# A change to a kernel

A Trainium2 kernel in Tile. Each change is traced through the code before it is run; then its result is given, and at the end why.

## The inputs

From the reference program:

~~~python
D_MODEL = 1024
BATCH = 1
SEQ = 256
DEPTH = 2
CHUNK = 64
GLA_HEADS = 4
GLA_DK = 64
GLA_DV = 128
GLA_RANK = 16
GLA_TAU = 16.0
RET_HEADS = 4
RET_DK = 128
RET_DV = 128
ROPE_BASE = 10000.0
D_FF = 2816
N_EXPERTS = 8
TOP_K = 2
D_FF_EXPERT = 1408
EPS = 1e-6
GLA_QK = GLA_HEADS * GLA_DK
GLA_V = GLA_HEADS * GLA_DV
RET_QK = RET_HEADS * RET_DK
RET_V = RET_HEADS * RET_DV
MIX_WIDTH = GLA_V + RET_V
IN_SPLITS = (GLA_QK, GLA_QK, GLA_V, GLA_V, GLA_RANK, RET_QK, RET_QK, RET_V, RET_V)
IN_WIDTH = sum(IN_SPLITS)
N_DENSE = (DEPTH + 1) // 2
N_MOE = DEPTH // 2
F32 = jnp.float32
GRID_W = 64
CTX_LEN = 256
N_MIXERS = 2
N_A = (DEPTH + 1) // 2
N_B = DEPTH // 2
N_MOD = 9
CONV_DIM = D_MODEL
CONV_W = 3
MLA_HEADS = 8
QK_NOPE = 128
QK_ROPE = 64
QK_HEAD = QK_NOPE + QK_ROPE
V_HEAD = 128
Q_LORA = 256
KV_LORA = 128
QK_SCALE = QK_HEAD ** -0.5
Q_BLOCK = 128
_drawn_inputs = setup_inputs
def setup_inputs(seed=0):
    out = dict(first_inputs(seed))
    for name, value in second_inputs(seed + 1).items():
        if name != "x":
            out[name + "_2"] = value
    return out
def setup_inputs(seed=0):
    import zlib
    import numpy as np
    out = dict(_drawn_inputs(seed))
    spreads = {}
    factors = {'norm_mix_g': 3.217,
     'norm_ffn_g': 2.972,
     'gla_b_alpha': 4.737,
     'gla_norm_g': 8.0,
     'ret_gn_g': 4.397,
     'ret_gn_b': 4.259,
     'ctx_2': 4.111,
     'mla_g_qa_2': 8.0,
     'mla_g_kva_2': 6.75,
     'mla_g_q_2': 8.0,
     'mla_g_k_2': 8.0}
    for name, (base, spread) in spreads.items():
        noise = np.random.default_rng([zlib.crc32(name.encode()), seed]).standard_normal(out[name].shape)
        drawn = base * np.exp(spread * noise) if base else spread * noise
        out[name] = __import__('jax').numpy.asarray(drawn.astype(out[name].dtype))
    for name, factor in factors.items():
        out[name] = (out[name] * factor).astype(out[name].dtype)
    return out
~~~

## The kernel

This version passes the check below. Parts that the changes do not touch are left out, as marked.

~~~python
from contextlib import ExitStack
import numpy as np
import concourse.bass as bass
import concourse.tile as tile
from concourse import mybir
from concourse._compat import with_exitstack
F32 = mybir.dt.float32
F32R = mybir.dt.float32r
I32 = mybir.dt.int32
AF = mybir.ActivationFunctionType
OP = mybir.AluOpType
AX = mybir.AxisListType
D = 1024
KD = 8
TOK = 256
FF = 2816
FE = 1408
NE = 8
EPS = 1e-6
PI = 3.14159265358979323846
C_ID, C_U, C_MF, C_MB, C_LT, C_LS, C_IO, C_P, C_IF = 0, 128, 256, 384, 512, 576, 704, 832, 960
C_RES = 1024
C_ROPE = C_RES
C_DEC = C_ROPE + 512
C_ALL = C_DEC + 4 * 384
# ... lines 26 to 32 stand in the diff
        self.nraw, self.nsplit = nraw, nsplit
        self.units, self.steps, self.deferred, self.behind = [], [], [], []
    def step(self, units, fn, late=False, after=0):
        self.steps.append((len(self.units), len(units), fn, late))
        self.units += units
        self.behind += [after] * len(units)
    def later(self, n, fn):
        self.deferred.append([n, fn])
    def settle(self):
        while self.deferred:
            self.deferred.pop(0)[1]()
    def run(self):
        nc, U = self.nc, self.units
        order = [i for i, u in enumerate(U) if u[1]]
        rank = {u: r for r, u in enumerate(order)}
# ... lines 48 to 51 left out
        for i, u in enumerate(U):
            if self.behind[i]:
                held.append([i, self.behind[i]])
                continue
            seq.append(i)
# ... lines 57 to 61 left out
        def loads():
            while st["load"] < len(U):
# ... lines 64 to 67 left out
                src = U[i][0]
                a, b = src.shape[1], src.shape[2]
                t = self.raw.tile([128, 2048], F32, name="raw")
                v = t[:, :a * b].rearrange("p (a b) -> p a b", a=a)
                nc.sync.dma_start(v, src)
                raws[i] = v
                st["load"] += 1
        def prep(i):
# ... lines 76 to 82 left out
            if layout is not None:
# ... lines 84 to 88 left out
            for pick in (layout[1] if layout is not None else [None]):
                hd, ld, sv = (h, l, v) if pick is None else (pick[0](h), pick[0](l), pick[1](v))
                nc.scalar.copy(hd, sv)
# ... lines 92 to 109 left out
        for a, n, fn, late in self.steps:
# ... lines 111 to 117 left out
            for i in range(a, a + n):
                if U[i][1]:
                    got.append(parts.pop(i))
                else:
                    assert i in raws
                    got.append(raws.pop(i))
# ... lines 124 to 134 left out
            for d in list(self.deferred):
                d[0] -= 1
                if d[0] < 0 and d in self.deferred:
                    self.deferred.remove(d)
                    d[1]()
def kmajor(w, k0, k1, c0, c1):
    return w[k0 * 128:k1 * 128, c0:c1].rearrange("(k p) n -> p k n", p=128)
@with_exitstack
def body(ctx: ExitStack, tc: tile.TileContext, A: dict, out: bass.AP):
    nc = tc.nc
    ps_a = ctx.enter_context(tc.tile_pool(name="psa", bufs=5, space=bass.MemoryType.PSUM))
    ps_m = ctx.enter_context(tc.tile_pool(name="psm", bufs=1, space=bass.MemoryType.PSUM))
    ps_t = ctx.enter_context(tc.tile_pool(name="pst", bufs=2, space=bass.MemoryType.PSUM))
# ... lines 148 to 154 stand in the diff
    def bank():
        return ps_a.tile([128, 512], F32, name="acc")
    def tbank():
        return ps_t.tile([128, 512], F32, name="tb")
    def T():
        return tmp.tile([128, 512], F32, name="T")
    ident = cst.tile([128, 128], F32, name="ident")
    crow = tmp.tile([8, 128], F32, name="crow", bufs=1)
    nc.scalar.dma_start(crow, A["c"].rearrange("o (n p) -> (o n) p", p=128))
    nc.scalar.dma_start(ident, A["consts"][:, C_ID:C_ID + 128])
    def const(pool, a, b):
        t = pool.tile([128, b - a], F32, name=f"const{a}")
        nc.gpsimd.dma_start(t, A["consts"][:, a:b])
        return t
    ones = cst.tile([128, 128], F32, name="ones")
    nc.vector.memset(ones, 1.0)
    pos = tmp.tile([128, 2], I32, name="pos", bufs=1)
# ... lines 172 to 260 stand in the diff
    def act(units, fn, layout=None, late=False):
# ... lines 262 to 268 stand in the diff
    def do(fn):
        S.step([], fn)
    H = cst.tile([128, KD, 512], F32, name="H")
    accs = cst.tile([128, 512], F32, name="accs")
    def rsqrt_ops(ms, n):
        y = tmp.tile([128, 32], F32, name="rs", bufs=2)[:, :n]
        t = tmp.tile([128, 32], F32, name="rst", bufs=2)[:, :n]
        u = tmp.tile([128, 32], F32, name="rsu", bufs=2)[:, :n]
        V = nc.vector
        return y, [
            lambda: V.tensor_scalar(y.bitcast(I32), ms.bitcast(I32), 1, None, op0=OP.logical_shift_right),
            lambda: V.tensor_scalar(y.bitcast(I32), y.bitcast(I32), -1.0, float(0x5f3759df), op0=OP.mult, op1=OP.add),
            lambda: V.tensor_mul(t, y, y),
            lambda: V.tensor_mul(t, t, ms),
            lambda: V.scalar_tensor_tensor(u, t, -10.0 / 3.0, t, op0=OP.add, op1=OP.mult),
            lambda: V.scalar_tensor_tensor(y, u, 5.0, y, op0=OP.add, op1=OP.mult),
            lambda: V.scalar_tensor_tensor(t, y, 9.0 / 64.0, y, op0=OP.mult, op1=OP.mult),
            lambda: V.scalar_tensor_tensor(t, t, -0.1875, ms, op0=OP.mult, op1=OP.mult),
            lambda: V.scalar_tensor_tensor(y, t, 0.5625, y, op0=OP.add, op1=OP.mult),
# ... lines 288 to 293 left out
    def mean_sq(parts, scale):
        ms = tmp.tile([128, 32], F32, name="ms", bufs=2)
        k = 0
        for p in parts:
            n = p.shape[1]
            nc.vector.tensor_scalar(ms[:, k:k + n], p, scale, EPS, op0=OP.mult, op1=OP.add)
            k += n
        return rsqrt(ms[:, :k], k)
    def bcast(dst, cols):
        for i, c in enumerate(cols):
            nc.tensor.transpose(dst[:, i * 128:(i + 1) * 128], c, ident)
    class Stat:
        def __init__(self, off):
            self.off = off
            self.s = slice(off, off + TOK)
            self.pend = self.R = None
        def add(self, m):
            src = H[:, m, self.s]
            if m == 0:
                nc.scalar.activation(accs[:, self.s], src, AF.Square)
                return
            sq = T()[:, :TOK]
            nc.scalar.activation(sq, src, AF.Square)
            if self.pend is not None:
# ... lines 318 to 322 left out
        def mm(self):
            self.p = tbank()
            self.sums(self.p, 0, [accs[:, self.s], self.pend])
        def sums(self, p, b0, src):
            src = [x for x in src if x is not None]
            for j, t_ in enumerate(src):
                for t in range(2):
                    mm(p[:, blk(b0 + t)], t_[:, blk(t)], ones, start=(j == 0 and t == 0 and b0 == 0),
                       stop=(j == len(src) - 1), skip_group_check=True)
        def rs_ops(self):
            ms = tmp.tile([128, 32], F32, name="ms", bufs=2)
            self.r, ops = rsqrt_ops(ms[:, :2], 2)
            src = self.p.rearrange("p (t c) -> p t c", c=128)[:, :2, 0]
            return [lambda: nc.vector.tensor_scalar(ms[:, :2], src, 1.0 / D, EPS, op0=OP.mult, op1=OP.add)] + ops
# ... lines 337 to 339 left out
        def spread(self):
            self.R = tbank()
            bcast(self.R, [self.r[:, t:t + 1].to_broadcast([128, 128]) for t in range(2)])
        def done(self):
            pass
        def modulate(self, hi, lo, a, b):
            def finish(m, t):
                v = T()[:, :TOK]
                nc.scalar.activation(hi[:, m, self.s], t, AF.Identity, scale=a[:, m:m + 1], bias=b[:, m:m + 1])
                if m % 2 == 0:
                    nc.vector.tensor_scalar(v, t, a[:, m:m + 1], b[:, m:m + 1], op0=OP.mult, op1=OP.add)
                else:
                    nc.scalar.activation(v, t, AF.Identity, scale=a[:, m:m + 1], bias=b[:, m:m + 1])
                nc.vector.tensor_sub(lo[:, m, self.s], v, hi[:, m, self.s].bitcast(F32))
            ts = []
            for m in range(KD):
                t = T()[:, :TOK]
                nc.vector.tensor_mul(t, H[:, m, self.s], self.R[:, :TOK])
                ts.append(t)
                if m == 0:
                    finish(0, t)
                    yield 0
                elif m > 1:
                    finish(m - 1, ts[m - 1])
                    yield m - 1
            finish(KD - 1, ts[KD - 1])
            yield KD - 1
    class Final(Stat):
        def __init__(self):
            super().__init__(0)
            self.acc2 = cst.tile([128, TOK], F32, name="acc2")
            self.sq, self.n = [], 0
        def add(self, m):
            for scale in (1.0, vc("final_g", m)):
                sq = T()[:, :TOK]
                nc.scalar.activation(sq, H[:, m, self.s], AF.Square, scale=scale)
                self.sq.append(sq)
        def take(self):
            if self.n == 0 and self.sq:
                self.p = tbank()
            for i, sq in enumerate(self.sq):
                for t in range(2):
                    mm(self.p[:, blk(i % 2 * 2 + t)], sq[:, blk(t)], ones, start=(self.n == 0), stop=True,
                       skip_group_check=True)
                    self.n += 1
            self.sq = []
        def mm(self):
            self.take()
        def rs(self):
            v = self.p.rearrange("p (t c) -> p t c", c=128)[:, :, 0]
            ms = tmp.tile([128, 32], F32, name="ms", bufs=2)
            nc.vector.tensor_scalar(ms[:, 0:2], v[:, 0:2], 1.0 / D, EPS, op0=OP.mult, op1=OP.add)
            nc.vector.tensor_scalar(ms[:, 2:4], v[:, 2:4], 1.0 / D, None, op0=OP.mult)
            nc.vector.scalar_tensor_tensor(ms[:, 2:4], ms[:, 0:2], EPS, ms[:, 2:4], op0=OP.mult, op1=OP.add)
            self.r = rsqrt(ms[:, 0:4], 4)
        def spread(self):
            self.R = tbank()
            bcast(self.R, [self.r[:, i:i + 1].to_broadcast([128, 128]) for i in (2, 3, 0, 1)])
            nc.scalar.copy(self.acc2, self.R[:, TOK:])
        def modulate(self, hi, lo, a, b):
            ag = cst.tile([128, KD], F32, name="A_final")
            nc.vector.tensor_mul(ag, a, vc("final_g", 0, KD))
# ... lines 402 to 415 left out
        mm(o, whi, xhi, start=first, stop=False, skip_group_check=True)
        mm(o, whi, xlo, start=False, stop=False, skip_group_check=True)
        mm(o, wlo, xhi, start=False, stop=last, skip_group_check=True)
    def dot_x(o, xhi, xlo, whi, wlo, first, last):
        mm(o, xhi, whi, start=first, stop=False, skip_group_check=True)
        mm(o, xhi, wlo, start=False, stop=False, skip_group_check=True)
        mm(o, xlo, whi, start=False, stop=last, skip_group_check=True)
# ... lines 423 to 429 left out
    def out_proj(st, w, nk, T_, resid, k0=0, split=False, hook=None, between=None, kouter=False, late=False):
# ... lines 431 to 434 left out
        if True:
            for cg, gi in order:
# ... lines 437 to 439 left out
                def fn(part, cg=cg, gi=gi, ka=ka, kb=kb, hold=hold, sp=sp, last=(gi == len(kg) - 1)):
# ... lines 441 to 445 left out
                    def run(o, j, s, first):
                        for k in range(ka, kb):
                            dot_w(o, whi[:, k - ka, blk(j)], wlo[:, k - ka, blk(j)], ghi[:, k, s], glo[:, k, s],
                                  first=(k == 0 and first), last=(k == nk - 1))
# ... lines 450 to 477 left out
    def swiglu(st, T_, nff, w1, w3, w2, resid, entry, gp, hook=None):
# ... lines 479 to 488 left out
        for pt in range(nparts):
            f0 = pt * nh
            for c0 in range(f0, f0 + nh, 2):
# ... lines 492 to 495 left out
                if c0 == 0:
                    def fn(p1, p3, n=n):
                        st["g"] = gp()
                        nh_ = T_ // TOK
                        B = [[bank() for _ in range(2)] for _ in range(nh_)]
                        def mm_half(h, kcs):
                            for kc in kcs:
                                for i, (whi, wlo) in enumerate((p1, p3)):
                                    for j in range(n):
                                        dot_w(B[h][i][:, half(j)], whi[:, kc, blk(j)], wlo[:, kc, blk(j)],
                                              st["a"][0][:, kc, half(h)], st["a"][1][:, kc, half(h)],
                                              first=(kc == 0 and j == 0), last=(kc == KD - 1))
                        entry(mm_half, lambda h: evac(B[h][0], B[h][1], 0, n, h * TOK, TOK))
# ... lines 509 to 511 left out
                def up(part, nm, hold=hold, n=n):
# ... lines 513 to 515 left out
                    for j in range(n):
                        o = hold[nm][j // per][:, (j % per) * T_:(j % per + 1) * T_]
                        for kc in range(KD):
                            dot_w(o, whi[:, kc, blk(j)], wlo[:, kc, blk(j)], st["a"][0][:, kc], st["a"][1][:, kc],
                                  first=(kc == 0 and j % per == 0), last=(kc == KD - 1))
# ... lines 521 to 571 left out
        def fn(raw):
            for g in range(2):
                p = tbank()
                for j in range(4):
                    nc.tensor.transpose(p[:, blk(j)], raw[:, 0, (g * 4 + j) * 128:(g * 4 + j + 1) * 128], ident)
                (nc.vector.tensor_copy if g else nc.scalar.copy)(
                    H[:, g * 4:g * 4 + 4, off + b * 128:off + b * 128 + 128], p.rearrange("p (j t) -> p j t", j=4))
# ... lines 579 to 604 left out
    def resid_of(gates, stats):
        def resid(m, o, h, last=True):
            g = gates()
            for i in (range(len(g)) if h is None else [h]):
                src = o[:, half(i)] if h is None else o
# ... lines 610 to 614 left out
    def mixer(l, s_in, ab, resid, pre_fill):
        w = A["w_in"][l]
        st, m = {}, {}
        P = {}
# ... lines 619 to 636 left out
        def first(pa, pq):
            ga, q = bank(), bank()
            def mm_half(h, kcs):
                for kc in kcs:
                    ah, al = st["a"][0][:, kc], st["a"][1][:, kc]
                    dot_w(ga[:, 0:256], pa[0][:, kc], pa[1][:, kc], ah, al, first=(kc == 0), last=(kc == KD - 1))
                    for j in range(2):
                        dot_w(q[:, half(j)], pq[0][:, kc, blk(j)], pq[1][:, kc, blk(j)], ah, al,
                              first=(kc == 0 and j == 0), last=(kc == KD - 1))
# ... lines 646 to 651 left out
            def fn(part):
                o = bank()
                for j in range(2):
                    for k in range(KD):
                        dot_w(o[:, half(j)], part[0][:, k, blk(j)], part[1][:, k, blk(j)],
                              st["a"][0][:, k], st["a"][1][:, k], first=(k == 0 and j == 0), last=(k == KD - 1))
                fn_out(o)
            act([kmajor(w, 0, KD, c0, c0 + 256)], fn)
        def stat_x(c0, fn_out, *mid):
            hold = {}
            def mk(u):
                def fn(part):
                    whi, wlo = part
                    if u == 0:
                        hold[0], hold[1] = bank(), bank()
                    for b in range(2):
                        for k in range(4):
                            kc = 4 * u + k
                            dot_x(hold[b], st["a"][0][:, kc, blk(b)], st["a"][1][:, kc, blk(b)], whi[:, k], wlo[:, k],
                                  first=(kc == 0), last=(kc == KD - 1))
                        if u == 1:
                            fn_out(b, hold[b])
                return fn
# ... lines 675 to 689 left out
        def b_piece():
            b = bank()
            first = True
            for t in range(2):
                for p in range(2):
# ... lines 695 to 697 left out
                    first = False
# ... lines 699 to 721 left out
        def score_piece():
            m["S"] = P["p"].tile([128, 1536], F32, name="S")[:, 0:1024].rearrange("p (h t) -> p h t", h=2)
            nc.gpsimd.memset(m["S"], 0.0)
            for kk, qq, mk in (("kf", "qf", C_MF), ("kb", "qb", C_MB)):
                bk = [bank(), bank()]
# ... lines 727 to 737 left out
        def state_piece():
            St = P["p"].tile([128, 3, 2, 128], F32, name="St")
            for n in range(3):
                bk = bank()
# ... lines 742 to 755 left out
        def go_piece():
            m["og"] = P["p"].tile([128, 2, 512], F32, name="og")
            for h in range(2):
                o = bank()
                first = True
                for p in range(2):
                    hd = 2 * p + h
                    for t in range(2):
                        mm(o[:, p * 256 + t * 128:p * 256 + t * 128 + 128], m["gv"][:, t, blk(hd)],
                           m["S"][:, h, blk(p * 2 + t)], start=first, stop=False, skip_group_check=True)
                        first = False
# ... lines 767 to 771 left out
        def head_stats(key, src):
# ... lines 773 to 778 left out
            m[key] = tmp.tile([128, 8], F32, name="hrs", bufs=2)
# ... lines 780 to 789 left out
        def g_norm2():
            st["g"] = a_tiles(P["p"], TOK)
            for i in range(2):
                R = tbank()
# ... lines 794 to 803 left out
            def fn(b, o):
                x = o.rearrange("p (h c) -> p h c", h=4)
                x1, x2 = x[:, :, 0:64], x[:, :, 64:128]
                c = trig[:, 0, b][:, None, :].to_broadcast([128, 4, 64])
                s = trig[:, 1, b][:, None, :].to_broadcast([128, 4, 64])
                ta, tb = T(), T()
                va = ta.rearrange("p (u h c) -> p u h c", u=2, h=4)
                vb = tb.rearrange("p (u h c) -> p u h c", u=2, h=4)
                nc.vector.tensor_mul(va[:, 0], x1, c)
                nc.vector.tensor_mul(va[:, 1], x2, c)
                nc.vector.tensor_mul(vb[:, 0], x2, s)
                nc.vector.tensor_mul(vb[:, 1], x1, s)
                tag = f"rq{b}" if name == "rq" else "qk"[b]
                r = P["p"].tile([128, 512], F32, name=tag).rearrange("p (h u c) -> p h u c", h=4, u=2)
                nc.gpsimd.tensor_sub(r[:, :, 0], va[:, 0], vb[:, 0])
                nc.gpsimd.tensor_add(r[:, :, 1], va[:, 1], vb[:, 1])
                m[name, b] = r.rearrange("p h u c -> p h (u c)")
            return fn
        def rot_tr(name, scale):
            def fn():
                m[name] = P["p"].tile([128, 4, 256], F32, name=f"{name}T")
                for b in range(2):
                    t = tbank()
                    for h in range(4):
                        nc.tensor.transpose(t[:, blk(h)], m[name, b][:, h], ident)
                    nc.scalar.activation(m[name][:, :, blk(b)], t.rearrange("p (h t) -> p h t", h=4), AF.Copy, scale=scale)
# ... lines 830 to 870 left out
            def fn(o):
                m[dst, i] = P["p"].tile([128, 512], F32, name={"sg0": "sg0", "sg2": "sg2", "srg0": "kb", "srg2": "rq0"}[f"{dst}{i}"])
                nc.scalar.activation(m[dst, i], o, AF.Silu)
# ... lines 874 to 904 left out
    def moe(s_in, s_out, ab, resid, context):
        st, m = {}, {}
        P = {}
# ... lines 908 to 995 left out
        def rest():
            n = nc.values_load(m["mi"][0:1, 0:1], min_val=0, max_val=TOK)
            with tc.If(n > 128):
                with tc.tile_pool(name="rest", bufs=1) as r:
                    over = r.tile([128, 2, NE], F32, name="over")
                    nc.vector.scalar_tensor_tensor(over, m["slot"], 127.5, m["ig"][:, :, 128:136], op0=OP.is_gt, op1=OP.mult)
                    for e in range(NE):
# ... lines 1003 to 1007 left out
                        for f in range(11):
# ... lines 1009 to 1012 left out
                                raw = r.tile([128, KD, 128], F32, name="raw")
# ... lines 1014 to 1029 left out
                            for c in range(KD):
                                dot_w(ob[c // 2][:, half(c % 2)], parts[2][0][:, c], parts[2][1][:, c], gh, gl,
                                      first=(f == 0 and c % 2 == 0), last=(f == 10))
# ... lines 1033 to 1043 left out
        def back(p):
            m["oht", p] = P["p"].tile([128, 2, TOK], F32R, name="oht", bufs=2)
            m["gs", p] = P["p"].tile([128, 2], F32, name="gs", bufs=2)
            for i in range(2):
                t = tbank()
                tv = t[:, 0:272].rearrange("p (b c) -> p b c", b=2)
                for b in range(2):
                    mm(tv[:, b], m["oh"][:, b, i].bitcast(F32), m["ig"][:, b], start=(b == 0), stop=True,
                       skip_group_check=True)
# ... lines 1053 to 1090 left out
            def fn():
                t = tbank()
                for j in range(n):
                    nc.tensor.transpose(t[:, blk(j)], v[:, blk(j)], ident)
                hi, lo = m["g", e]
                tv = t[:, :n * 128].rearrange("p (k s) -> p k s", k=n)
                split_to(hi[:, c:c + n], lo[:, c:c + n], tv)
# ... lines 1098 to 1106 left out
        for e in range(NE):
# ... lines 1108 to 1111 left out
            for cg, (c0, c1) in enumerate(((0, 512), (512, 1024), (1024, FE))):
                n = (c1 - c0) // 128
                for nm, w in ((1, W1), (3, W3)):
                    for u in range(2):
                        def fn(part, e=e, p=p, i=i, cg=cg, n=n, nm=nm, u=u, hold=hold, idx=cg * 4 + (nm == 3) * 2 + u):
                            whi, wlo = part
                            if idx == 0:
                                m["g", e] = [P["p"].tile([128, 11, 128], F32R, name=f"g{q}") for q in range(2)]
                            if u == 0:
                                hold[nm] = bank()
                            xh, xl = m["xg", e]
                            for k in range(4):
                                kc = 4 * u + k
                                dot_x(hold[nm][:, :n * 128], xh[:, kc], xl[:, kc], whi[:, k], wlo[:, k],
                                      first=(kc == 0), last=(kc == KD - 1))
                            for f in plan.pop((e, idx), []):
                                f()
                            if nm == 3 and u == 1:
                                s, v = T()[:, :n * 128], T()[:, :n * 128]
                                nc.scalar.activation(s, hold[1][:, :n * 128], AF.Silu)
                                nc.vector.tensor_mul(v, s, hold[3][:, :n * 128])
                                at(e, idx + 1, turn(4 * cg, n, v, e))
# ... lines 1134 to 1137 left out
                    def fn(part, e=e, p=p, i=i, cg=cg, gi=gi, ka=ka, kb=kb, yb=yb, idx=12 + cg * 3 + gi):
                        whi, wlo = part
                        if gi == 0:
                            yb[cg] = bank()
                        gh, gl = m["g", e]
                        for k in range(ka, kb):
                            dot_x(yb[cg], gh[:, k], gl[:, k], whi[:, k - ka], wlo[:, k - ka], first=(k == 0), last=(k == 10))
                        for f in plan.pop((e, idx), []):
                            f()
                        if gi == 2:
                            if i == 0 and cg == 0:
                                m["yn", p] = [P["p"].tile([128, 2, D], F32R, name=f"yn{q}") for q in range(2)]
                            yh, yl = m["yn", p]
                            s = slice(cg * 512, cg * 512 + 512)
                            g = m["gs", p][:, i:i + 1]
                            v = T()
                            nc.scalar.activation(yh[:, i, s], yb[cg], AF.Copy, scale=g)
                            nc.scalar.activation(v, yb[cg], AF.Copy, scale=g)
                            nc.vector.tensor_sub(yl[:, i, s], v, yh[:, i, s].bitcast(F32))
# ... lines 1157 to 1174 left out
    def mla(ab, stats, resid):
        P = {}
# ... lines 1177 to 1267 left out
        def uq(part0, part1):
# ... lines 1269 to 1271 left out
            for h2 in range(4):
                bn, bt = bank(), bank()
                for j in range(2):
                    xh, xl = m["cqh"][0][:, half(j)], m["cqh"][1][:, half(j)]
                    whi, wlo = parts[j][0][:, 0], parts[j][1][:, 0]
                    for hh in range(2):
                        dot_w(bn[:, half(hh)], whi[:, blk(2 * h2 + hh)], wlo[:, blk(2 * h2 + hh)], xh, xl,
                              first=(j == 0 and hh == 0), last=(j == 1))
# ... lines 1280 to 1322 left out
        def ukv(part):
# ... lines 1324 to 1327 left out
            def ksums(h):
                for t in range(4):
                    mm(pk[:, blk(t)], ksq[h][:, blk(t)], m["win"][:, 0, 128 - h:256 - h], start=False, stop=(h == 7),
                       skip_group_check=True)
            for h in range(8):
# ... lines 1333 to 1335 left out
                if h == 0:
                    qsums(*m["sums"])
                    chain("qrs", m["sums"][1], 2)
                    for t in range(4):
                        mm(pk[:, blk(t)], m["kr2"][0:64, blk(t)], ones[0:64, :], start=(t == 0), stop=False,
                           skip_group_check=True)
# ... lines 1342 to 1373 left out
        def pair_rows(rs, h2, n, eng):
            rp = T()[:, :n * 128]
            src = rs[:, :, 2 * h2:2 * h2 + 2]
# ... lines 1377 to 1382 left out
        def qfin(h2):
            rs = m["qrs"]
            R = tbank()
# ... lines 1386 to 1394 left out
        def kfin(h2):
            rs = m["krs"]
            for hh in range(2):
                h = 2 * h2 + hh
                R = tbank()
# ... lines 1400 to 1431 left out
        def attend(h, pt):
            if h == 4:
                st["g"][0].parts.append(P["b"].tile([128, 4, TOK], F32R, name="qn0"))
# ... lines 1435 to 1439 left out
        def head(h):
            def fn():
                if h == 0:
                    st["g"] = (Halves(P["b"].tile([128, 4, TOK], F32R, name="ghi")),
                               P["b"].tile([128, KD, TOK], F32R, name="glo"))
                nxt = h // 2 + 1
                if h % 2 == 0 and nxt < 4:
                    qrows(nxt)
                    krows(nxt)
                if h < 8:
                    pend[h] = [scores(h, 0)]
                pt = turn(pend.pop(h - 1)) if h > 0 else None
                if h < 8:
                    shares(*pend[h][0])
                    pend[h].append(scores(h, 1))
                if nxt < 4:
                    if h % 2 == 0:
                        qfin(nxt)
                        ktail(nxt)
                    else:
                        kfin(nxt)
                        qrope(nxt)
                if h > 0:
                    attend(h - 1, pt)
                if h < 8:
                    shares(*pend[h][1])
                if h in (6,7):
                    S.ahead(1)
# ... lines 1468 to 1470 left out
        out_proj(st, A["mla_w_o_2"][0], KD, TOK, resid, kouter=True, between=head(8))
        do(close_pool)
        do(close_pool)
    def conv(stats, ab, resid, hook):
        P = {}
        st, m = {}, {}
        w = A["sc_w_in_2"][0]
# ... lines 1478 to 1486 left out
        fill(1, 2)
        for m2 in range(4):
            hold = {}
            def products(nm, part, hs, kcs, hold=hold):
                whi, wlo = part
                for kc in kcs:
                    for h in hs:
                        for j in range(2):
                            dot_w(hold[nm, h][:, half(j)], whi[:, kc, blk(j)], wlo[:, kc, blk(j)],
                                  st["a"][0][:, kc, half(h)], st["a"][1][:, kc, half(h)],
                                  first=(kc == 0 and j == 0), last=(kc == KD - 1))
            def alloc(nm, hold=hold):
                for h in range(2):
                    hold[nm, h] = bank()
            def out_c(hold=hold):
                for h in range(2):
                    hold["cs", h] = T()
                    nc.scalar.copy(hold["cs", h], hold["c", h])
            def out_u(m2=m2, hold=hold):
                for h in range(2):
# ... lines 1507 to 1509 left out
                    y = hold["y", h] = T()
                    for j in range(2):
                        v = y[:, half(j)]
                        wc = lambda tap: vc("sc_conv_2", tap * 8 + 2 * m2 + j)
                        nc.scalar.activation(v, cu[:, j, 1:257], AF.Copy, scale=wc(1))
                        nc.vector.scalar_tensor_tensor(v, cu[:, j, 0:256], wc(0), v, op0=OP.mult, op1=OP.add)
                        nc.vector.scalar_tensor_tensor(v, cu[:, j, 2:258], wc(2), v, op0=OP.mult, op1=OP.add)
# ... lines 1517 to 1522 left out
            def unit(nm, m2=m2):
                c0 = {"b": 0, "c": D, "u": 2 * D}[nm] + m2 * 256
                return kmajor(w, 0, KD, c0, c0 + 256)
            if m2 == 0:
                def fn(pc_, pu, alloc=alloc, products=products, out_c=out_c, out_u=out_u):
                    alloc("c")
                    alloc("u")
                    def mm_half(h, kcs):
                        for kc in kcs:
                            products("c", pc_, [h], [kc])
                            products("u", pu, [h], [kc])
                    entry_of(st, stats, ab)(mm_half)
                    out_c()
                    out_u()
# ... lines 1537 to 1553 left out
        out_proj(st, A["sc_w_out_2"][0], KD, 512, resid, split=True, hook=hook)
        do(close_pool)
    def ffn(name, stats, ab, w1, w3, w2, resid, pre_fill, hook=None):
        P = {}
# ... lines 1558 to 1565 left out
        if T_ == TOK:
            fill(pre_fill[0], 2)
# ... lines 1568 to 1570 left out
        fill(pre_fill[1], 2)
# ... lines 1572 to 1574 left out
        swiglu(st, T_, 22, w1, w3, w2, resid, entry_of(st, stats, ab), gp, hook)
        do(close_pool)
    def taker(s):
        def hook():
            s.mm()
            s.rs()
        return hook
    load_tokens(A["x"][0], 0, 0)
    load_tokens(A["x"][0], 0, 1)
    s_a = Stat(0)
    def first_stats():
        s_a.mm()
        s_a.rs()
# ... lines 1588 to 1600 stand in the diff
        load_tokens(A["ctx_2"][0], TOK, 0)
        load_tokens(A["ctx_2"][0], TOK, 1)
        def squares():
            for k in range(KD):
                s_c.add(k)
            s_c.flush()
        do(squares)
    for l in range(2):
        cols = {}
        def ab_of(which, l=l, cols=cols):
            def fn():
                if which not in cols:
                    g = vc("norm_mix_g" if which == 0 else "norm_ffn_g", 8 * l, 8)
                    cols[which] = [(scale_cols(f"1{l}{which}", g, getmod(1, l, 3 * which + 1)[:, 0]),
                                    getmod(1, l, 3 * which)[:, 0])]
                return cols[which]
# ... lines 1617 to 1623 left out
        if l == 0:
            rate(0.65)
            ffn("ffn_a", [s_f], ab_of(1), A["ffn_w1"][0], A["ffn_w3"][0], A["ffn_w2"][0], r2, (2, 2))
# ... lines 1627 to 1632 left out
    fill(2, 2)
    stats = [stat, s_c]
    for l in range(2):
        cols = {}
        def ab_of2(which, n=2, l=l, cols=cols):
            def fn():
                if which not in cols:
                    cols[which] = [(scale_cols(f"2{l}{which}{i}", vc("g_norm_2", 24 * l + 8 * which, 8),
                                               getmod(2, l, 3 * which + 1)[:, i]), getmod(2, l, 3 * which)[:, i])
                                   for i in range(n)]
                return cols[which]
            return fn
        def gate_of(which, n=2, l=l, cols=cols):
            def fn():
                k = ("g", which)
                if k not in cols:
                    g = getmod(2, l, 3 * which + 2)
                    cols[k] = [g[:, i] if which == 1 else half_cols(f"2{l}{which}{i}", g[:, i]) for i in range(n)]
                return cols[k]
# ... lines 1652 to 1656 left out
        ffn(f"ffn_b{l}", stats, ab_of2(0), A["ffn_w1_2"][l, 0], A["ffn_w3_2"][l, 0], A["ffn_w2_2"][l, 0],
# ... lines 1658 to 1660 left out
        if l == 0:
# ... lines 1662 to 1667 left out
            ffn("ffn_c0", stats, ab_of2(2), A["ffn_w1_2"][l, 1], A["ffn_w3_2"][l, 1], A["ffn_w2_2"][l, 1],
                resid_of(gate_of(2), new), (0, 1), taker(new[0]))
            stats = new
        else:
            rate(0.0)
            new = [Stat(0)]
            mla(ab_of2(1), stats, resid_of(gate_of(1, 1), new))
            need((2, l, 3))
            need((2, l, 4))
            ffn("ffn_c1", new, ab_of2(2, 1), A["ffn_w1_2"][l, 1], A["ffn_w3_2"][l, 1], A["ffn_w2_2"][l, 1],
                resid_of(gate_of(2, 1), None), (4, 0))
    def store():
        for b in range(2):
            o = rawp.tile([128, 2048], F32, name="raw")
            for g in range(2):
                p = tbank()
                for j in range(4):
                    nc.tensor.transpose(p[:, blk(j)], H[:, g * 4 + j, blk(b)], ident)
                (nc.vector.tensor_copy if g else nc.scalar.copy)(o[:, g * 512:(g + 1) * 512], p)
# ... lines 1687 to 1694 stand in the diff
    i = np.arange(128)
    c[:, C_ID:C_ID + 128] = np.eye(128)
    same = (i[:, None] // 64) == (i[None, :] // 64)
    c[:, C_U:C_U + 128] = np.where(same & (i[:, None] <= i[None, :]), 1.0 / 16, 0.0)
    c[:, C_MF:C_MF + 128] = same & (i[None, :] >= i[:, None])
    c[:, C_MB:C_MB + 128] = same & (i[None, :] < i[:, None])
    for a in range(0, 128, 32):
        for f in range(16):
            c[a + 16 + f, C_P + a + f] = -1.0
            c[a + f, C_P + a + 16 + f] = 1.0
    half = np.arange(64, dtype=np.float32)
    c[:, C_IF:C_IF + 64] = np.power(10000.0, (-(half / np.float32(64))).astype(np.float64)).astype(np.float32)
    c[:, C_LS:C_LS + 128] = i[:, None] < i[None, :]
    c[:, C_IO:C_IO + 128] = i[None, :]
    e = np.arange(8)
    c[:, C_LT:C_LT + 64] = (e[None, :] < e[:, None]).astype(np.float32).reshape(-1)
    t = np.arange(256)
    inv = np.power(10000.0, (-(np.arange(16, dtype=np.float32) / np.float32(16))).astype(np.float64)).astype(np.float32)
    rows = (t // 64).astype(np.float32)
    cols = (t % 64).astype(np.float32)
    ang = np.stack([rows[None, :] * inv[:, None], cols[None, :] * inv[:, None]]).astype(np.float64)
    cos = np.repeat(np.cos(ang)[:, None], 2, axis=1).reshape(64, 256)
    sin = np.repeat(np.sin(ang)[:, None], 2, axis=1).reshape(64, 256)
    c[:, C_ROPE:C_ROPE + 256] = np.tile(cos, (2, 1))
    c[:, C_ROPE + 256:C_ROPE + 512] = np.tile(sin, (2, 1))
    lg = np.log(1.0 - 2.0 ** (-5.0 - np.arange(4)))
    s = t[:, None]
    d = t[None, :]
    for h in range(4):
        m = np.where(s // 64 == d // 64, np.exp(lg[h] * np.abs(d - s)), np.where(s // 64 < d // 64,
                     np.exp(lg[h] * np.abs(d - s)), 0.0))
        o = C_DEC + h * 384
        c[:, o:o + 256] = m[0:128]
# ... lines 1728 to 1738 stand in the diff
            r += n
    return v
def kernel(**inputs):
    import concourse.bacc as _bacc
    from concourse.bass_utils import run_bass_kernel_spmd as _run
    nc = _bacc.Bacc("TRN2", target_bir_lowering=False, num_devices=1)
    arrays, aps = {}, {}
    named = [(n, np.ascontiguousarray(inputs[n])) for n in _INS] + [("consts", _constants()), ("vecs", _vectors(inputs))]
    for name, a in named:
        arrays[f"in_{name}_dram"] = a
        aps[name] = nc.dram_tensor(f"in_{name}_dram", a.shape, mybir.dt.from_np(a.dtype), kind="ExternalInput").ap()
    out = nc.dram_tensor("out_0_dram", (1, TOK, D), F32, kind="ExternalOutput").ap()
    with tile.TileContext(nc) as tc:
# ... lines 1752 to 1754 left out
~~~

## The check

Each version is built for the chip and then run in the instruction-level simulator with its race detector on. The run must end, and the outputs must be finite and agree with the reference within bounds. A version can fail by a data race, a semaphore race, a deadlock, NaN or inf, wrong values, a read of memory that it has not written, or a refusal by the build. The simulator fills memory that was never written with NaN and refuses most reads of bytes that still belong to an earlier tile. Tile gives a tile its slot at its first write; tiles of one tag take their slots in the order in which the code first writes them, while other ready work may be reordered; a deadlock over slots is found when the kernel is built.

## Change 1, to the kernel above

~~~diff
--- before.py
+++ after.py
@@ -26,7 +26,9 @@
 VECS = [[("norm_mix_g", 16), ("norm_ffn_g", 16), ("final_g", 8), ("gla_norm_g", 8), ("ret_gn_g", 8), ("ret_gn_b", 8),
          ("g_norm_2", 48)],
         [("c_2", 8), ("c_ctx_2", 8), ("sc_conv_2", 24), ("mla_g_qa_2", 2), ("mla_g_kva_2", 1), ("mla_g_q_2", 2),
-         ("mla_g_k_2", 2)]]
+         ("mla_g_k_2", 2), ("b_mod_2_0", 72)],
+        [("ada_b", 96)],
+        [("b_mod_2_1", 72)]]
 class Stream:
     def __init__(self, nc, raw, split, nraw, nsplit):
         self.nc, self.raw, self.split = nc, raw, split
@@ -148,7 +150,7 @@
     cst = ctx.enter_context(tc.tile_pool(name="cst", bufs=1))
     rawp = ctx.enter_context(tc.tile_pool(name="rawp", bufs=5))
     splp = ctx.enter_context(tc.tile_pool(name="splp", bufs=3))
-    tmp = ctx.enter_context(tc.tile_pool(name="tmp", bufs=6))
+    tmp = ctx.enter_context(tc.tile_pool(name="tmp", bufs=5))
     ctx.enter_context(tc.manual_schedule())
     S = Stream(nc, rawp, splp, 5, 3)
     mm = nc.tensor.matmul
@@ -172,89 +174,112 @@
     nc.gpsimd.dma_start(pos, A["positions"].rearrange("o (t p) -> p (o t)", p=128), allow_slow_non_contiguous=True)
     inv = T()
     nc.gpsimd.dma_start(inv[:, :64], A["consts"][:, C_IF:C_IF + 64])
-    col, VT, rows = {}, {}, []
-    for g in range(2):
-        t = T()
-        nc.gpsimd.dma_start(t[:, :128], A["vecs"][g * 128:(g + 1) * 128, :])
+    col = {}
+    rows = T()
+    nc.gpsimd.dma_start(rows.rearrange("p (g c) -> p g c", g=4), A["vecs"].rearrange("(g p) c -> p g c", p=128))
+    for g, names in enumerate(VECS):
         r = 0
-        for name, n in VECS[g]:
-            col[name] = (g, r)
+        for name, n in names:
+            col[name] = g * 128 + r
             r += n
-        rows.append(t)
+    VT = cst.tile([128, 512], F32, name="vec")
     def vc(name, i, n=1):
-        g, r = col[name]
-        return VT[g][:, r + i:r + i + n]
-    cond1 = cst.tile([128, KD, 32], F32, name="cond1")
-    cond2 = cst.tile([128, KD, 32], F32, name="cond2")
-    nc.vector.memset(cond1, 0.0)
-    nc.vector.memset(cond2, 0.0)
-    brow = cst.tile([128, 512], F32, name="brow")
-    nc.vector.memset(brow, 0.0)
+        return VT[:, col[name] + i:col[name] + i + n]
+    cond = cst.tile([128, KD, 32], F32, name="cond")
+    nc.vector.memset(cond, 0.0)
+    one = cst.tile([128, 35], F32, name="one")
+    nc.vector.memset(one, 0.0)
+    nc.vector.memset(one[:, 2:3], 1.0)
     pc = tbank()
     nc.tensor.transpose(pc[:, 0:8], crow, ident[0:8, 0:8])
-    nc.scalar.activation(cond1[:, :, 0], pc[:, 0:8], AF.Silu)
+    nc.scalar.activation(cond[:, :, 0], pc[:, 0:8], AF.Silu)
     def vectors():
-        for g in range(2):
-            p = tbank()
-            nc.tensor.transpose(p[:, :128], rows[g][:, :128], ident)
-            VT[g] = cst.tile([128, 128], F32, name=f"vec{g}")
-            nc.vector.tensor_copy(VT[g], p[:, :128])
-        nc.scalar.activation(cond2[:, :, 0], vc("c_2", 0, 8), AF.Silu)
-        nc.scalar.activation(cond2[:, :, 1], vc("c_ctx_2", 0, 8), AF.Silu)
+        p = tbank()
+        for g in range(4):
+            nc.tensor.transpose(p[:, g * 128:(g + 1) * 128], rows[:, g * 128:(g + 1) * 128], ident)
+        nc.vector.tensor_copy(VT, p)
+        nc.scalar.activation(cond[:, :, 1], vc("c_2", 0, 8), AF.Silu)
+        nc.scalar.activation(cond[:, :, 2], vc("c_ctx_2", 0, 8), AF.Silu)
     MOD = {}
     queue = []
     def getmod(*key):
         if key not in MOD:
             S.settle()
         return MOD[key]
-    def mod_steps(key, w, b, c0, ncols, cond, nvec):
-        R = ncols // 4
-        kpu = 2048 // ncols
-        nblk = R // 128
-        state = {}
-        def finish():
-            row = brow
+    def mod_steps(key, w, bias, off, c0, ci, nvec):
+        state = {"acc": None, "started": False}
+        def columns():
             p = tbank()
-            for q in range(nblk):
-                nc.tensor.transpose(p[:, q * 128:(q + 1) * 128], row[:, q * 128:(q + 1) * 128], ident)
-            m = cst.tile([128, nvec, ncols // 128], F32, name=f"mod_{key}")
-            pv = p[:, :nblk * 128].rearrange("p (b j i) -> p i j b", j=4, i=32)
+            nc.tensor.transpose(p[:, 0:128], state["row"], ident)
+            v, half_ = divmod(c0 // 512, 2)
+            mk_ = (key[0], key[1], v)
+            if half_ == 0:
+                state["m"] = HALF[mk_] = cst.tile([128, nvec, KD], F32, name=f"mod{key[0]}{key[1]}{v}")
+            m = HALF[mk_]
+            pv = p[:, 0:128].rearrange("p (j i) -> p i j", j=4)[:, ci:ci + nvec]
+            o = col[bias] + off + c0 // 128
+            nc.vector.tensor_add(m[:, :, 4 * half_:4 * half_ + 4], pv,
+                                 VT[:, o:o + 4][:, None, :].to_broadcast([128, nvec, 4]))
+            if half_:
+                MOD[mk_] = m
+        def to_row():
+            row = state["row"] = tmp.tile([128, 128], F32, name="mrow", bufs=1)
+            nc.scalar.copy(row, state["bank"][:, 0:128])
+            S.later(1, columns)
+        def reduce():
+            bk, acc = state["bank"], state["acc"]
             for i in range(nvec):
-                nc.vector.tensor_copy(m[:, i].rearrange("p (j b) -> p j b", j=4), pv[:, i])
-            for v in range(ncols // D):
-                MOD[key[0], key[1], c0 // D + v] = m[:, :, 8 * v:8 * v + 8]
+                e = one[:, 2 - ci - i:34 - ci - i]
+                for j in range(4):
+                    mm(bk[32 * j:32 * j + 32, 0:128], e, acc[:, i, j * 128:(j + 1) * 128],
+                       start=(i == 0 and not state["started"]), stop=(i == nvec - 1), skip_group_check=True)
+            to_row()
         def mk(u):
-            def fn(raw):
+            def fn(raw, pe):
                 if u == 0:
+                    S.settle()
                     state["bank"] = ps_m.tile([128, 512], F32, name="mod")
-                if u == 2:
-                    for i in range(nvec):
-                        nc.gpsimd.dma_start(brow[i:128:32, :R], b[c0:c0 + ncols].rearrange("(j r) -> j r", j=4))
                 bk = state["bank"]
-                for k in range(kpu):
-                    kc = u * kpu + k
-                    for j in range(4):
-                        mm(bk[32 * j:32 * j + 32, :R], cond[:, kc, :], raw[:, k, j * R:(j + 1) * R],
-                           start=(kc == 0), stop=(kc == KD - 1))
-                if (u + 1) * kpu == KD:
-                    nc.vector.tensor_add(brow[:, :R], bk[:, :R], brow[:, :R])
-                    S.later(1, finish)
+                if pe:
+                    for k in range(4):
+                        kc = 4 * u + k
+                        for j in range(4):
+                            mm(bk[32 * j:32 * j + 32, 0:128], cond[:, kc, :], raw[:, k, j * 128:(j + 1) * 128],
+                               start=(not state["started"]), stop=(kc == KD - 1 and state["acc"] is None),
+                               skip_group_check=True)
+                        state["started"] = True
+                else:
+                    first = state["acc"] is None
+                    if first:
+                        state["acc"] = tmp.tile([128, 2, 512], F32, name="acc", bufs=1)
+                    acc = state["acc"]
+                    for k in range(4):
+                        for i in range(nvec):
+                            c = cond[:, 4 * u + k, ci + i:ci + i + 1]
+                            if first and k == 0:
+                                nc.scalar.activation(acc[:, i], raw[:, k], AF.Copy, scale=c)
+                            else:
+                                nc.vector.scalar_tensor_tensor(acc[:, i], raw[:, k], c, acc[:, i], op0=OP.mult, op1=OP.add)
+                if u == 1:
+                    if state["acc"] is None:
+                        to_row()
+                    else:
+                        S.later(1, reduce)
             return fn
-        for u in range(KD // kpu):
-            src = w[u * kpu * 128:(u + 1) * kpu * 128, c0:c0 + ncols].rearrange("(k p) n -> p k n", p=128)
-            queue.append((key, src, mk(u)))
+        for u in range(2):
+            queue.append((key, w[u * 512:(u + 1) * 512, c0:c0 + 512].rearrange("(k p) n -> p k n", p=128), mk(u)))
+    HALF = {}
     for l in range(2):
-        for g in range(3):
-            mod_steps((1, l, g), A["ada_w"][l], A["ada_b"][l], g * 2048, 2048, cond1, 1)
+        for g in range(12):
+            mod_steps((1, l, g // 4), A["ada_w"][l], "ada_b", 48 * l, g * 512, 0, 1)
     for l in range(2):
-        for g in range(4):
-            mod_steps((2, l, g), A["w_mod_2"][l], A["b_mod_2"][l], g * 2048, 2048, cond2, 2)
-        mod_steps((2, l, 4), A["w_mod_2"][l], A["b_mod_2"][l], 8192, 1024, cond2, 2)
+        for g in range(18):
+            mod_steps((2, l, g // 4), A["w_mod_2"][l], f"b_mod_2_{l}", 0, g * 512, 1, 2)
     pace = {"rate": 0.0, "due": 0.0}
-    def fill(n, after=0):
+    def fill(n, after=0, pe=True):
         for _ in range(min(n, len(queue))):
             key, src, fn = queue.pop(0)
-            S.step([(src, False)], fn, after=after)
+            S.step([(src, False)], lambda raw, fn=fn: fn(raw, pe), after=after)
     def need(key):
         while any(q[0] == key for q in queue):
             fill(1, 2)
@@ -262,7 +287,7 @@
         S.step([(u, True, layout) for u in units], fn, late)
         pace["due"] += pace["rate"]
         if pace["due"] >= 1:
-            fill(int(pace["due"]))
+            fill(int(pace["due"]), 0, False)
             pace["due"] -= int(pace["due"])
     def rate(r):
         pace["rate"], pace["due"] = r, 0.0
@@ -1588,13 +1613,14 @@
         s_a.spread()
     for k in range(KD):
         do(lambda k=k: s_a.add(k))
-    fill(2)
+    fill(1)
+    do(vectors)
+    fill(1)
     do(first_stats)
     do(angles)
     fill(3)
     do(lambda: S.ahead(2))
     fill(3, 2)
-    do(vectors)
     stat = s_a
     s_c = Stat(TOK)
     def context():
@@ -1687,8 +1713,8 @@
             nc.sync.dma_start(out[0, b * 128:(b + 1) * 128, :], o[:, 0:1024])
     do(store)
     S.run()
-_INS = ['x', 'c', 'positions', 'ada_w', 'ada_b', 'w_in', 'gla_w_alpha', 'gla_b_alpha', 'w_out', 'ffn_w1', 'ffn_w3',
-        'ffn_w2', 'router_w', 'moe_w1', 'moe_w3', 'moe_w2', 'ctx_2', 'w_mod_2', 'b_mod_2', 'ffn_w1_2', 'ffn_w3_2',
+_INS = ['x', 'c', 'positions', 'ada_w', 'w_in', 'gla_w_alpha', 'gla_b_alpha', 'w_out', 'ffn_w1', 'ffn_w3',
+        'ffn_w2', 'router_w', 'moe_w1', 'moe_w3', 'moe_w2', 'ctx_2', 'w_mod_2', 'ffn_w1_2', 'ffn_w3_2',
         'ffn_w2_2', 'sc_w_in_2', 'sc_w_out_2', 'mla_w_a_2', 'mla_w_uq_2', 'mla_w_ukv_2', 'mla_w_o_2']
 def _constants():
     c = np.zeros((128, C_ALL), np.float32)
@@ -1728,11 +1754,14 @@
         c[:, o + 256:o + 384] = m[128:256, 128:256]
     return c
 def _vectors(inputs):
-    v = np.zeros((256, 128), np.float32)
-    for g in range(2):
+    v = np.zeros((512, 128), np.float32)
+    for g, names in enumerate(VECS):
         r = g * 128
-        for name, n in VECS[g]:
-            a = np.asarray(inputs[name]).reshape(-1)
+        for name, n in names:
+            if name.startswith("b_mod_2_"):
+                a = np.asarray(inputs["b_mod_2"])[int(name[-1])]
+            else:
+                a = np.asarray(inputs[name]).reshape(-1)
             if name in ("mla_g_q_2", "mla_g_k_2"):
                 a = np.concatenate([a, a[128:192]])
             v[r:r + n] = a.reshape(n, 128)
~~~

### Trace

1. The diff, hunk by hunk.
 - VECS: two more groups, with bias rows `b_mod_2_0` (72), `ada_b` (96), `b_mod_2_1` (72).
 - `tmp` pool: default bufs 6 to 5, so tag `T` loses a slot of 2048 bytes.
 - Setup: one `rows` tile in `T`, one `VT` [128,512], one `cond` [128,8,32], a new `one` [128,35]; `cond1`, `cond2`, `brow` go.
 - `vectors`: four transposes into one `tbank`, one copy, two Silu writes.
 - `mod_steps`: groups of 512 columns in two units; new tiles `mrow` and `acc` (bufs=1 in `tmp`); one `ps_m` bank; deferred `reduce` and `columns`.
 - `fill` gains `pe`; `act` passes False.
 - Start order: `do(vectors)` moves between the first two fills.
 - `_INS` drops the biases; `_vectors` has 512 rows.

2. Do the bias rows fit and match? Group 0 is 16+16+8+8+8+8+48 = 112 rows. Group 1 is 8+8+24+2+1+2+2 = 47, plus 72 = 119. Groups 2 and 3 are 96 and 72. All are at most 128, so `g * 128 + r` never overlaps. `ada_b` holds 2·6144 = 12288 = 96·128 values, and `48 * l` is 6144/128. `b_mod_2[l]` holds 9216 = 72·128. The source [512,128] rearranged to p, g, c matches `rows`, and transpose g puts row r of the group in column `g*128+r`. `vc` and `o = col[bias] + off + c0 // 128` agree with that.

3. Are unit counts and keys kept? Before, a 2048-column group had 8 units and the 1024-column one 4: 24 per layer for kind 1, 36 for kind 2. Now 12·2 = 24 and 18·2 = 36. `g // 4` gives 0..2 and 0..4, and four groups of 512 columns are the old 2048, so `need((2, l, 3))` still covers vectors 6 and 7. The start fills 1+1+3+3 = 8 units, again vectors 0 and 1. A unit is 4·512 = 2048 floats, exactly a `raw` tile.

4. PE path, first group, ci=0, nvec=1. Unit 0: kc 0..3. At k=0 `started` is False for all four j, since `state["started"] = True` follows the j loop. Each j thus has `start` in its own 32-partition quadrant; the Trainium skill's PSUM page says `first_mm` clears the bank only in the quadrants written, so no quadrant clears another. Unit 1: kc 4..7 adds, then `to_row` copies the bank's 128 columns. All 128 rows were written, because each matmul has 32 stationary columns. No unwritten byte is read.

5. Vector path, both units with `pe` False, nvec=2, ci=1. Unit 0, k=0: ScalarE writes `acc[:, 0]` and `acc[:, 1]` scaled by `cond[:, 0, 1:2]` and `cond[:, 0, 2:3]`. At k=1..3 VectorE adds in place. Unit 1 has `first` False and adds all four k. `acc[:, i]` is then the sum over the 8 k blocks per partition, and a ones column must sum the partitions. `reduce` takes `e = one[:, 2 - ci - i:34 - ci - i]`: i=0 gives 1:33, with the 1.0 at column 1; i=1 gives 0:32, with it at column 2. For ci=0 it is 2:34, column 0. Widths are 32 and 34 ≤ 35. Start is set at i=0 in each quadrant and not at i=1, which adds zeros in the first vector's row and its value in its own. Correct.

6. Mixed groups? PE then vector: `started` is True and the reduction adds onto the partial sums, with start False. Vector then PE: `started` is False at kc=4, so the PE starts the bank, and `reduce` later adds. No contribution is counted twice, as each unit takes only one branch.

7. Layout of `columns`. The row of output j, vector i is 32j+ci+i. After the transpose, `p (j i) -> p i j` with j=4 gives [128, nvec, 4] at ci. Column c0+128j+p goes to `m[:, :, 4*half_+j]`, where the old layout put column block 8v+.... With c0=512, v=0, half 1, indices 4..7: right. The add has one PSUM input, `pv`; `VT` is in SBUF and both start at partition 0, so no quadrant or two-PSUM fault arises. `MOD` is set only once both halves are written.

8. Is `VT` written before the first `columns`? The steps are unit 0, `vectors`, unit 1. Only unit 1 defers `columns`, so the copy into `VT` comes first. Unit 0 reads `cond[:, kc, :]` with columns 1 and 2 still 0.0, and later units see them filled. Rows 1 and 2 of that bank are then inconsistent sums, but kind 1 reads only `ci:ci+nvec` = row 0. The ScalarE write after the PE read is an ordinary hazard that Tile tracks.

9. Can bufs=1 `acc`, `mrow` or the `mod` bank block? At u=0, `S.settle()` pops `reduce`; `reduce` appends `columns`; the while loop pops that too. So all readers of the earlier `acc`, bank and `mrow` are issued before the next group writes. Units come from a FIFO queue, so two groups never overlap. In the normal countdown the loop is over `list(self.deferred)`, so an appended `columns` is not counted in the same pass.

10. `tbank` has two slots. `columns` takes one in about four times as many places as the old `finish`. At the start `s_a.R` stays live and `columns` takes the other slot, writes it and reads it in one call, so it frees at once. Could a later `columns` fall between steps while two `R` or two `p` tiles wait for readers? `entry_of` and the helpers deciding where `spread` is called are left out. The old `finish` also took a bank on a deferred step. Not shown to close either way.

11. `T` with five slots. At the start `inv` and `rows` hold two, leaving three, as before with 6−3. `modulate` needs `t` of m−1, `t` of m and `v`: three. In `moe` the held `v` is read one unit later, before the next `s` and `v`: two. `conv` holds two `cs` and then two `y`, each `y` taken after the last read of its `cs`: two at a time. The product of `b` with `y` and the MLA row tiles are in lines left out, so the peak there cannot be formed. In the printed places five suffice.

12. Space per partition. `T` −2048, `brow` −2048, one `cond` −1024, `VT` against two vec tiles +1024, `acc` +4096, `mrow` +512, `one` 140 padded to about 160. Net about +672 bytes; the `mod` tiles total the same bytes as before. Growth is small and the total cannot be formed, since most pools are left out.

13. Operands: `AF.Copy` with a [128,1] scale and `scalar_tensor_tensor` with a column scalar are SBUF F32. The 32-partition outputs start at 0/32/64/96, a column tile as the Trainium skill's TensorE page requires. GpSimd only issues a DMA and touches no PSUM. The printed uses of `ada_b` and `b_mod_2` as DRAM inputs are gone together with their `_INS` names.

14. Weighing. No printed line leads to a fault: sums, quadrants, bias columns and deferral order all close. The riskiest new access is the `VT` read in `columns`, closed by `do(vectors)` before the second `fill(1)`, with the reuse of `acc` closed by `S.settle()` at u=0. What remains is a possible slot deadlock from `T` at 5 or from more frequent `tbank` use, then a tight space total. Forecast: the version passes.

Verdict before the run: it passes the check (chance of passing: 71 in 100).

### Result

The version passed the check.

## Why change 1 passed

A near version read memory that it had not written, or went out of bounds:

~~~text
RuntimeError: Attempt to read data for sbuf tensor vec_90 (id: 12) accessed memory that's uninitialized
~~~

From that version to this one:

~~~diff
--- before.py
+++ after.py
@@ -1614,5 +1614,7 @@
     for k in range(KD):
         do(lambda k=k: s_a.add(k))
-    fill(2)
+    fill(1)
+    do(vectors)
+    fill(1)
     do(first_stats)
     do(angles)
@@ -1620,5 +1622,4 @@
     do(lambda: S.ahead(2))
     fill(3, 2)
-    do(vectors)
     stat = s_a
     s_c = Stat(TOK)
~~~

The riskiest read is in `columns`: `VT[:, o:o + 4]`, the bias that used to arrive by its own DMA into `brow`. `VT`'s only writer is `nc.vector.tensor_copy(VT, p)` inside `vectors`.

The first group has two units. Unit 1 calls `to_row()`, which queues `S.later(1, columns)`; the next group's u == 0 also forces it through `S.settle()`. So the first `columns` is issued soon after the second filled unit. This version places `do(vectors)` between the two `fill(1)` calls, ahead of unit 1, so the copy precedes every `columns`.

The near version had `fill(2)`, then more fills, and `do(vectors)` only after `fill(3, 2)`. Its `columns` for the first groups were then traced before the copy. Its message names `vec_90`, which matches the tile named "vec"; it does not name the reading instruction. Before the change `VT` was a dict that only `vectors` filled, so no step ahead of `vectors` can have read it through `vc`. The one new read of `VT` is in `columns`, and the two hunks move nothing but the `vectors` step.

The deciding rule comes from the code and the message: Tile orders conflicting accesses to a tile as the code issues them, so a read issued before its only write finds unwritten bytes. In the passing kernel before the change the bias came through `brow`, so a late `vectors` did no harm.

The trace in hindsight. The forecast was right. Step 8 decided it: the copy into `VT` precedes the first `columns`, because only unit 1 defers it. The near version's message bears that out. The recount agrees: 112 and 119 rows, 24 and 36 units per layer, about 672 bytes of net growth.

Step 10 (`tbank` slots), step 11 (five `T` slots in `conv` and the MLA code) and step 12 (space) rested on left-out lines. The pass settles that the build found no slot deadlock and no lack of space; it settles nothing about a chip, where this version was not run.

To carry over. When a constant that had its own load is moved into a tile filled by a later step, find the first deferred function that reads that tile and check that the filling step is issued before it.
